# A change to a kernel

A Trainium2 kernel in Tile. Each change is traced through the code before it is run; then its result is given, and at the end why.

## The reference

~~~python
import jax, jax.numpy as jnp
from jax import lax
import numpy as np
D_MODEL = 1024
BATCH = 1
SEQ = 1024
DEPTH = 1
N_META = 16
CHUNK = 64
META_PAD = (-N_META) % CHUNK
DN_HEADS = 8
DN_DK = 128
DN_DV = 128
DN_QK = DN_HEADS * DN_DK
DN_VW = DN_HEADS * DN_DV
DN_CONV = 5
SC_WIDTH = 1024
SC_CONV = 3
D_FF = -(-8 * D_MODEL // (3 * 256)) * 256
RMS_EPS = 1e-6
L2_EPS = 1e-6
SPLIT_SIZES = [DN_QK, DN_QK, DN_VW, DN_VW, 2 * DN_HEADS, 2 * DN_HEADS,
               SC_WIDTH, SC_WIDTH, SC_WIDTH, D_MODEL, D_MODEL]
W_IN_COLS = sum(SPLIT_SIZES)
SPLIT_POINTS = list(np.cumsum(SPLIT_SIZES)[:-1].tolist())
kernel_name = "hybrid_deltanet_shortconv_encoder"
def rmsnorm(x, w):
    xf = x.astype(jnp.float32)
    y = xf * lax.rsqrt(jnp.mean(xf * xf, axis=-1, keepdims=True) + RMS_EPS)
    return (y * w.astype(jnp.float32)).astype(x.dtype)
def l2norm(t):
    return t * lax.rsqrt(jnp.sum(t * t, axis=-1, keepdims=True) + L2_EPS)
def depthwise_conv_centred(x, w):
    K, C = w.shape
    r = K // 2
    return lax.conv_general_dilated(
        x, w[:, None, :].astype(x.dtype), window_strides=(1,), padding=[(r, r)],
        dimension_numbers=("NWC", "WIO", "NWC"), feature_group_count=C)
def chunk_gated_delta_rule(q, k, v, g, beta):
    Bsz, T, H, dk = q.shape
    dv = v.shape[-1]
    N = T // CHUNK
    def chunks(t):
        return t.reshape(Bsz, N, CHUNK, H, t.shape[-1]).transpose(0, 1, 3, 2, 4)
    q, k, v = chunks(q), chunks(k), chunks(v)
    g = g.reshape(Bsz, N, CHUNK, H).transpose(0, 1, 3, 2)
    beta = beta.reshape(Bsz, N, CHUNK, H).transpose(0, 1, 3, 2)
    g = jnp.cumsum(g, axis=-1)
    tri = jnp.tril(jnp.ones((CHUNK, CHUNK), dtype=bool))
    strict = jnp.tril(jnp.ones((CHUNK, CHUNK), dtype=bool), -1)
    decay = jnp.exp(jnp.where(tri, g[..., :, None] - g[..., None, :], -jnp.inf))
    kk = jnp.einsum("bnhid,bnhjd->bnhij", k, k)
    lmat = jnp.where(strict, beta[..., :, None] * kk * decay, 0.0)
    a = lmat + jnp.eye(CHUNK, dtype=lmat.dtype)
    rhs = jnp.concatenate([v * beta[..., None], k * (beta * jnp.exp(g))[..., None]], axis=-1)
    sol = lax.linalg.triangular_solve(a, rhs, left_side=True, lower=True, unit_diagonal=True)
    u, w = sol[..., :dv], sol[..., dv:]
    qk = jnp.einsum("bnhid,bnhjd->bnhij", q, k) * decay
    q_dec = q * jnp.exp(g)[..., None]
    g_last = g[..., -1]
    k_dec = k * jnp.exp(g_last[..., None] - g)[..., None]
    xs = tuple(jnp.moveaxis(t, 1, 0) for t in (qk, q_dec, k_dec, u, w, jnp.exp(g_last)))
    def step(S, inp):
        qk_c, qd_c, kd_c, u_c, w_c, gl_c = inp
        v_new = u_c - jnp.einsum("bhcd,bhde->bhce", w_c, S)
        o_c = (jnp.einsum("bhcd,bhde->bhce", qd_c, S)
               + jnp.einsum("bhij,bhje->bhie", qk_c, v_new))
        S = S * gl_c[..., None, None] + jnp.einsum("bhcd,bhce->bhde", kd_c, v_new)
        return S, o_c
    S0 = jnp.zeros((Bsz, H, dk, dv), jnp.float32)
    _, o = lax.scan(step, S0, xs)
    return o.transpose(1, 0, 3, 2, 4).reshape(Bsz, T, H, dv)
def gated_deltanet_bidir(q, k, v, z, b_raw, a_raw, conv_w, A_log, dt_bias, norm_w):
    Bsz, L, _ = q.shape
    f32 = jnp.float32
    qkv = jax.nn.silu(depthwise_conv_centred(jnp.concatenate([q, k, v], axis=-1), conv_w)).astype(f32)
    qc, kc, vc = jnp.split(qkv, [DN_QK, 2 * DN_QK], axis=-1)
    qc = l2norm(qc.reshape(Bsz, L, DN_HEADS, DN_DK)) * (DN_DK ** -0.5)
    kc = l2norm(kc.reshape(Bsz, L, DN_HEADS, DN_DK))
    vc = vc.reshape(Bsz, L, DN_HEADS, DN_DV)
    beta = jax.nn.sigmoid(b_raw.astype(f32)).reshape(Bsz, L, 2, DN_HEADS)
    g = -jnp.exp(A_log.astype(f32)) * jax.nn.softplus(
        a_raw.astype(f32).reshape(Bsz, L, 2, DN_HEADS) + dt_bias.astype(f32))
    def pad(t):
        return jnp.pad(t, [(0, 0), (META_PAD, 0)] + [(0, 0)] * (t.ndim - 2))
    qp, kp, vp, bp, gp = pad(qc), pad(kc), pad(vc), pad(beta), pad(g)
    o_fwd = chunk_gated_delta_rule(qp, kp, vp, gp[:, :, 0], bp[:, :, 0])
    def flip(t):
        return jnp.flip(t, axis=1)
    o_bwd = flip(chunk_gated_delta_rule(flip(qp), flip(kp), flip(vp), flip(gp[:, :, 1]), flip(bp[:, :, 1])))
    o = (o_fwd + o_bwd)[:, META_PAD:]
    o = o * lax.rsqrt(jnp.mean(o * o, axis=-1, keepdims=True) + RMS_EPS) * norm_w.astype(f32)
    o = o * jax.nn.silu(z.reshape(Bsz, L, DN_HEADS, DN_DV).astype(f32))
    return o.reshape(Bsz, L, DN_VW).astype(z.dtype)
def setup_inputs(seed: int = 0) -> dict:
    key = jax.random.key(seed)
    ks = jax.random.split(key, 20)
    f32 = jnp.float32
    def nrm(k, shape, scale):
        return jax.random.normal(k, shape, f32) * scale
    x = jax.random.normal(ks[0], (BATCH, SEQ, D_MODEL), f32)
    meta_tokens = nrm(ks[1], (N_META, D_MODEL), 1.0)
    norm1_w = 1.0 + nrm(ks[2], (DEPTH, D_MODEL), 0.02)
    w_in = nrm(ks[3], (DEPTH, D_MODEL, W_IN_COLS), D_MODEL ** -0.5)
    dn_conv_w = nrm(ks[4], (DEPTH, DN_CONV, DN_QK * 2 + DN_VW), DN_CONV ** -0.5)
    A_log = jnp.log(jax.random.uniform(ks[5], (DEPTH, 2, DN_HEADS), f32, 1.0, 16.0))
    dt = jnp.exp(jax.random.uniform(ks[6], (DEPTH, 2, DN_HEADS), f32, np.log(1e-3), np.log(1e-1)))
    dt_bias = dt + jnp.log(-jnp.expm1(-dt))
    dn_norm_w = 1.0 + nrm(ks[7], (DEPTH, DN_DV), 0.02)
    sc_conv_w = nrm(ks[8], (DEPTH, SC_CONV, SC_WIDTH), SC_CONV ** -0.5)
    w_branch_dn = nrm(ks[9], (DEPTH, DN_VW, D_MODEL), DN_VW ** -0.5)
    w_branch_sc = nrm(ks[10], (DEPTH, SC_WIDTH, D_MODEL), SC_WIDTH ** -0.5)
    w_out = nrm(ks[11], (DEPTH, D_MODEL, D_MODEL), D_MODEL ** -0.5)
    norm2_w = 1.0 + nrm(ks[12], (DEPTH, D_MODEL), 0.02)
    w_gate_up = nrm(ks[13], (DEPTH, D_MODEL, 2 * D_FF), D_MODEL ** -0.5)
    w_down = nrm(ks[14], (DEPTH, D_FF, D_MODEL), D_FF ** -0.5)
    final_norm_w = 1.0 + nrm(ks[15], (D_MODEL,), 0.02)
    return {"x": x, "meta_tokens": meta_tokens, "norm1_w": norm1_w, "w_in": w_in,
            "dn_conv_w": dn_conv_w, "A_log": A_log, "dt_bias": dt_bias, "dn_norm_w": dn_norm_w,
            "sc_conv_w": sc_conv_w, "w_branch_dn": w_branch_dn, "w_branch_sc": w_branch_sc,
            "w_out": w_out, "norm2_w": norm2_w, "w_gate_up": w_gate_up, "w_down": w_down,
            "final_norm_w": final_norm_w}
def reference(x, meta_tokens, norm1_w, w_in, dn_conv_w, A_log, dt_bias, dn_norm_w,
              sc_conv_w, w_branch_dn, w_branch_sc, w_out, norm2_w, w_gate_up, w_down,
              final_norm_w):
    Bsz = x.shape[0]
    meta = jnp.broadcast_to(meta_tokens[None].astype(x.dtype), (Bsz, N_META, x.shape[-1]))
    h_res = jnp.concatenate([meta, x], axis=1)
    for l in range(DEPTH):
        h = rmsnorm(h_res, norm1_w[l])
        proj = h @ w_in[l]
        (q, k, v, z, b_raw, a_raw, sc_b, sc_c, sc_x, gate_a, gate_b) = jnp.split(proj, SPLIT_POINTS, axis=-1)
        o_dn = gated_deltanet_bidir(q, k, v, z, b_raw, a_raw, dn_conv_w[l], A_log[l], dt_bias[l], dn_norm_w[l])
        y_a = o_dn @ w_branch_dn[l]
        y_b = (sc_b * depthwise_conv_centred(sc_c * sc_x, sc_conv_w[l])) @ w_branch_sc[l]
        merged = jax.nn.sigmoid(gate_a) * y_a + jax.nn.sigmoid(gate_b) * y_b
        h_res = h_res + merged @ w_out[l]
        h2 = rmsnorm(h_res, norm2_w[l])
        gu = h2 @ w_gate_up[l]
        h_res = h_res + (jax.nn.silu(gu[..., :D_FF]) * gu[..., D_FF:]) @ w_down[l]
    out = rmsnorm(h_res, final_norm_w)
    return out[:, N_META:]
_drawn_inputs = setup_inputs
def setup_inputs(seed=0):
    import zlib
    import numpy as np
    out = dict(_drawn_inputs(seed))
    spreads = {}
    factors = {'meta_tokens': 3.73,
     'norm1_w': 2.724,
     'dn_norm_w': 29.639,
     'norm2_w': 13.373,
     'final_norm_w': 8.189}
    for name, (base, spread) in spreads.items():
        noise = np.random.default_rng([zlib.crc32(name.encode()), seed]).standard_normal(out[name].shape)
        drawn = base * np.exp(spread * noise) if base else spread * noise
        out[name] = __import__('jax').numpy.asarray(drawn.astype(out[name].dtype))
    for name, factor in factors.items():
        out[name] = (out[name] * factor).astype(out[name].dtype)
    return out
~~~

## The kernel

This version passes the check below. Parts that the changes do not touch are left out, as marked.

~~~python
from contextlib import ExitStack
import concourse.bass as bass
import concourse.tile as tile
from concourse import mybir
from concourse.masks import make_identity
from concourse._compat import with_exitstack
F32 = mybir.dt.float32
F32R = mybir.dt.float32r
I32 = mybir.dt.int32
AF = mybir.ActivationFunctionType
ALU = mybir.AluOpType
PSUM = bass.MemoryType.PSUM
DRAM = bass.MemoryType.DRAM
P = 128
D = 1024
KT = 8
SEQ = 1024
META = 16
L = SEQ + META
C0 = 48
LP = C0 + L
H = 8
NC = 8
# ... lines 24 to 27 left out
OQ, OK, OV, OZ, OBA, OSB, OSC, OSX, OGA, OGB = (
    0, 1024, 2048, 3072, 4096, 4128, 5152, 6176, 7200, 8224)
class Clock:
    def __init__(self):
        self.T = {e: 0.0 for e in ("pe", "dve", "act", "pool", "sp")}
        self.end = dict(self.T)
        self.seen, self.tags, self.free = {}, {}, {}
        self.table, self.ring, self.stalls = 0, 0.0, 0.0
    def region(self, ap):
        t, a = ap.tensor, ap.ap
        key = t.name
        if key not in self.seen:
# ... lines 40 to 51 left out
        p, lo = divmod(ap.offset, a[0][0])
        return key, p, p + a[0][1], lo, lo + 1 + sum(s * (n - 1) for s, n in a[1:])
    def known(self, ap, write=False, e=None):
        key, p0, p1, lo, hi = self.region(ap)
        t = self.free.get(key, 0.0) if write else 0.0
        for r in self.seen[key]:
            if r[0] < p1 and p0 < r[1] and r[2] < hi and lo < r[3]:
                t = max(t, 0.0 if e == "pe" == r[6] else r[4], r[5] if write or ap.space == PSUM and e != r[6] else 0.0)
        return t
    def note(self, ap, write, end, e):
        key, p0, p1, lo, hi = self.region(ap)
# ... lines 63 to 117 left out
    def did(self, e, op, a, kw):
        aps = [x for x in a if hasattr(x, "tensor") and hasattr(x, "ap")]
# ... lines 120 to 125 left out
        ready = max([self.known(x, False, e) for x in ins] + [self.known(x, True, e) for x in outs])
        if e == "sp":
# ... lines 128 to 144 left out
            end = land + 100
        else:
# ... lines 147 to 157 left out
            end = start + took
        self.end[e] = end
# ... lines 160 to 165 left out
        self.engine, self.name, self.clock = engine, name, clock
# ... lines 167 to 178 left out
def encoder_layer(ctx: ExitStack, tc: tile.TileContext, x, meta, norm1_w, w_in,
                  dn_conv_w, A_log, dt_bias, dn_norm_w, sc_conv_w, w_bdn, w_bsc,
                  w_out, norm2_w, w_gu, w_down, final_w, out):
    clock = Clock()
    nc = Engines(tc.nc, clock)
    x, out = x[0], out[0]
    w_in, w_bdn, w_bsc, w_out, w_gu, w_down = (
# ... lines 186 to 188 left out
    wp = ctx.enter_context(tc.tile_pool(name="wp", bufs=2))
    ap_ = ctx.enter_context(tc.tile_pool(name="ap", bufs=1))
    ps = ctx.enter_context(tc.tile_pool(name="ps", bufs=3, space=PSUM))
    dr = ctx.enter_context(tc.tile_pool(name="dr", bufs=1, space=DRAM))
    cnt = {"n": 0}
    def uid(s):
        cnt["n"] += 1
        return f"{s}_{cnt['n']}"
    def s4(n=1024):
        return tp.tile([P, 1024], F32, tag="s4", name=uid("s4"), bufs=4)[:, :n]
# ... lines 199 to 205 left out
        lock["bank"] = ps.tile([P, 512], F32, tag="v", name=uid("pv"), bufs=1)
        return lock["bank"]
    rot = {"i": 0, "later": False}
    def psany():
        rot["i"] += 1
        return (psm, psm, psm, psd, psd, pss, pss, psv)[rot["i"] % 8]()
# ... lines 212 to 214 left out
    def transpose(dst, src, n=P):
        nc.tensor.transpose(dst, src, ident[:n, :n])
    def split(hi, lo, src):
        nc.scalar.copy(hi, src)
        nc.vector.tensor_tensor(out=lo, in0=src, in1=hi.bitcast(F32), op=ALU.subtract)
# ... lines 220 to 223 left out
        return pool.tile(shape, F32, tag=tag, name=uid("raw"), bufs=1)
# ... lines 225 to 228 left out
    def wload(src, c0, n=P):
        wh, wl, raw = staged([P, KT, P])
# ... lines 231 to 233 left out
    def wrows(src, r0):
        wh, wl, raw = staged([P, KT * P])
# ... lines 236 to 238 left out
    def dense(po, w, xx, t0, n, m=P):
        wh, wl = w
        xh, xl = xx
        for k in range(KT):
            xhk, xlk = xh[k], xl[k]
            mm(po[:m, :n], wh[:, k, :m], xhk[:, t0:t0 + n], start=(k == 0), stop=False)
            mm(po[:m, :n], wh[:, k, :m], xlk[:, t0:t0 + n], start=False, stop=False)
            mm(po[:m, :n], wl[:, k, :m], xhk[:, t0:t0 + n], start=False, stop=(k == KT - 1))
    minus_half = keep.tile([P, 9], F32, name="minus_half")
    nc.gpsimd.memset(minus_half, -0.5)
    def rsqrt(y, a, plus=None):
# ... lines 250 to 259 left out
    def sub(out, a, b):
        nc.vector.tensor_tensor(out=out, in0=a, in1=b, op=ALU.subtract)
    def norm_T(t, rs, hn):
# ... lines 263 to 281 left out
        b22, t1, t2, t3 = (m[:, :, c] for m in m32)
# ... lines 283 to 287 left out
    def turn_T2(c):
        b21h, b21l = (m[:, :, c].bitcast(F32) for m in mov["B21"])
        t2 = m32[2][:, :, c]
        sub(t2, b21h, t2)
        nc.vector.tensor_tensor(out=t2, in0=t2, in1=b21l, op=ALU.add)
    p_d = [dr.tile([P, SEQ], F32, name=f"p_d{i}") for i in range(KT)]
    yc_d = [dr.tile([P, SEQ], F32, name=f"yc_d{i}") for i in range(KT)]
    ta_d = [dr.tile([P, SEQ], F32, name=f"ta_d{i}") for i in range(KT)]
    tb_d = [dr.tile([P, SEQ], F32, name=f"tb_d{i}") for i in range(KT)]
    z_d = [dr.tile([P, SEQ], F32, name=f"z_d{i}") for i in range(H)]
    o_d = [dr.tile([P, SEQ], F32, name=f"o_d{i}") for i in range(KT)]
    xn_d = [dr.tile([P, D], F32, name=f"xn_d{i}") for i in range(KT)]
    cols = keep.tile([P, 25], F32, name="cols")
    def low(shape, dtype=F32R):
        return [ap_.tile([P, n, *shape], dtype, tag=f"al{i}", name=uid("al")) for i, n in enumerate((4, 2, 2))]
    def eighths(tiles):
        return [t[:, i] for t in tiles for i in range(t.shape[1])]
    low_tiles = low([LP])
    high_tiles = [ap_.tile([P, 4, LP], F32R, tag=f"ah{i}", name=f"hTh{i}") for i in range(2)]
    hx = eighths(high_tiles), eighths(low_tiles)
    ph1 = ctx.enter_context(ExitStack())
    c1 = ph1.enter_context(tc.tile_pool(name="c1", bufs=1))
    d1 = ph1.enter_context(tc.tile_pool(name="d1", bufs=1))
    HALF = ((0, 520), (520, 520))
    QCH = ((0, 336), (336, 320), (656, 384))
    QUERY = ((14, 322), *QCH[1:])
# ... lines 314 to 320 stand in the diff
        return on("dve")
# ... lines 322 to 328 stand in the diff
        def step(self):
            t0 = T["dve"]
            r = next(self.gen, "end")
            if r == "end":
                self.done = True
            else:
                self.ready = r
            return T["dve"] - max(t0, T["pe"])
    lanes = {"conv": [], "short": [], "fs": [], "norm": []}
    spent = {"conv": 0.0, "short": 0.0, "fs": 0.0, "norm": 0.0}
    def enqueue(lane, gen):
        j = Job(gen)
        if not lanes[lane]:
            spent[lane] = max(spent[lane], min(spent.values()))
        lanes[lane].append(j)
        return j
    def force(job):
        lock["forced"] = True
        for q in lanes.values():
            if job in q:
                while not job.done:
                    while not q[0].done:
                        q[0].step()
                    q.pop(0)
        lock["forced"] = False
    WEIGHT = {"conv": 1.0, "short": 1.0, "fs": 4.0, "norm": 0.1}
    rest = []
    t_h = {n: dr.tile([P, 4, 512], F32, name=f"sum_{n}") for n in ("T1", "T2", "T3", "T4")}
    def block_sums():
        a, b = (d1.tile([P, 2, L], F32, tag="kq", name=uid("tt"), bufs=3).rearrange("p a t -> p (a t)")[:, :2048]
                .rearrange("p (k t) -> p k t", k=4) for _ in range(2))
        first = slice(C0 + META, C0 + META + 512)
        second = slice(C0 + META + 512, C0 + META + 1024)
# ... lines 362 to 403 left out
    def dense_steps(po, w, xx, t0, n, sweep=False):
# ... lines 405 to 408 left out
        if sweep:
            order.sort(key=lambda e: e[1])
        for i, (k, j) in enumerate(order):
# ... lines 412 to 417 left out
    def later(t, f):
        late.append((t, f))
        if not rot["later"]:
            run_late(True)
    def run_late(flush=False):
        while late and (flush or late[0][0] <= T["pe"]):
            late.pop(0)[1]()
    raws = []
    def row_buffer():
        if len(raws) >= 3:
            force(raws[-3])
        return d1.tile([P, 1044], F32, tag="ra", name=uid("ra"), bufs=3)
    held_halves = set()
    next_half = [0]
    def free_halves():
# ... lines 433 to 439 stand in the diff
        if hold:
            held_halves.add(i)
            return t, i
        return t
    def conv_job(raw, dst, col, st_, first):
        for h0, hn in ((first, 520 - first), HALF[1]):
            acc = dst[:, h0:h0 + hn]
            while st_["rows"] < h0 + hn + 4:
                yield max(T["pe"], T["dve"]) + 300
            yield after(raw[:, h0:h0 + hn + 4], acc)
            for t in (0, 1, 3, 4):
                nc.vector.scalar_tensor_tensor(out=acc, in0=raw[:, h0 + t:h0 + t + hn], scalar=wc[:, t, col:col + 1],
# ... lines 452 to 459 left out
    def u_qkv(h, i, w):
        st_ = heads[h]
        col = (8 + h, h, 16 + h)[i]
        raw = None
        sub = {"rows": 0}
        for ci, (t0, n) in enumerate(QUERY if i == 1 else QCH):
            po = psm()
            yield from dense_steps(po, w, hx, t0, n, sweep=(h == i == ci == 0))
            if raw is None:
# ... lines 469 to 474 left out
                dst = (st_["kq"][:, 0], st_["kq"][:, 1], st_["vT"])[i]
                raw = row_buffer()
# ... lines 477 to 479 left out
            def evict(raw=raw, dst=dst, po=po, t0=t0, n=n, ci=ci):
# ... lines 481 to 484 left out
            if ci == 1:
                job = enqueue("conv", conv_job(raw, dst, col, sub, META if i == 1 else 0))
                raws.append(job)
        key = ("tk", "tq", "tv")[i]
        def watch():
            return job.done
        st_[key] = watch
    def short_job(cx, j):
        for i in range(2):
            while not free_halves():
                yield T["pe"] + 200
            yc, held = half_buffer(True)
# ... lines 497 to 505 left out
            nc.sync.dma_start(yc_d[j][:, 512 * i:512 * i + 512], yc[:, :512])
            held_halves.discard(held)
    def u_short(j, i, w):
        st_ = shorts[j]
        if i < 2:
            for t0, n in ((14, 322), (336, 320), (656, 384)):
                po = psm()
                yield from dense_steps(po, w, hx, t0, n)
                if "cx" not in st_:
                    st_["cx"] = row_buffer()
                    nc.gpsimd.memset(st_["cx"][:, 1026:1028], 0.0)
                    raws.append(Job(iter(())))
                sl = st_["cx"][:, t0 - 14:t0 - 14 + n]
                def evict(sl=sl, po=po, n=n):
                    if i == 0:
                        nc.scalar.copy(sl, po[:, :n])
                    else:
                        nc.vector.tensor_tensor(out=sl, in0=po[:, :n], in1=sl, op=ALU.mult)
                later(pe(), evict)
            if i == 1:
                run_late(True)
                st_["job"] = enqueue("short", short_job(st_["cx"], j))
                raws[st_["ri"]] = st_["job"]
# ... lines 529 to 535 stand in the diff
                    T["pe"] += 100
                    yield
                yc, held = half_buffer(True)
                nc.sync.dma_start(yc, yc_d[j][:, 512 * i2:512 * i2 + 512])
                po = psm()
                yield from dense_steps(po, w, hx, META + 512 * i2, 512)
                def evict(yc=yc, held=held, po=po, i2=i2):
                    nc.vector.tensor_tensor(out=yc, in0=po, in1=yc, op=ALU.mult)
                    nc.sync.dma_start(p_d[j][:, 512 * i2:512 * i2 + 512], yc)
                    held_halves.discard(held)
                later(pe(), evict)
    def u_z(h, w):
        for i in range(2):
            po = psm()
            yield from dense_steps(po, w, hx, META + 512 * i, 512)
            def evict(po=po, i=i):
# ... lines 552 to 555 left out
            later(pe(), evict)
    def cs(c):
        return slice(META + c * P, META + (c + 1) * P)
    B = lambda b: slice(32 * b, 32 * b + 32)
# ... lines 560 to 614 left out
    def g_norm(h, st_):
# ... lines 616 to 624 left out
        def square(src, dst, p=P):
# ... lines 626 to 628 left out
        def tok(c2):
# ... lines 630 to 639 left out
        nxt = tok(0)
# ... lines 641 to 649 left out
        for c2 in range(4):
            pt, t = nxt
            if c2 < 3:
                nxt = tok(c2 + 1)
# ... lines 654 to 683 left out
        ready = lambda c: (c, 0) in st_["exp"] and (c, 1) in st_["exp"]
# ... lines 685 to 722 left out
    def g_inv(h, st_):
        NP = st_["NP"]
        yield from take("inv")
        E = psv().rearrange("p (d c i) -> p d c i", d=2, c=NC)
# ... lines 727 to 745 left out
        job = enqueue("fs", fs_job(h, fN, fP))
        while not job.done:
            yield T["pe"] + 100
        XT = dn.tile([P, 2, 512], F32, tag="fN", name=uid("XT"))
# ... lines 750 to 759 left out
        pairs = ((0, 0, 1), (0, 2, 3), (1, 1, 0), (1, 3, 2))
        T2 = dn.tile([P, NC, 32], F32, tag="T2", name=uid("T2"))
# ... lines 762 to 793 left out
        lo, hi = slice(0, 64), slice(64, 128)
        T3 = XT[:, 0].rearrange("p (c i) -> p c i", c=NC)
# ... lines 796 to 831 left out
    def g_scan(h, st_):
# ... lines 833 to 841 left out
        O = st_["O"] = dn.tile([P, NC, P], F32, tag="o", name=uid("o"), bufs=2)
        oacc = [O[:, c] for c in range(NC)]
        bank = newbank()
# ... lines 845 to 856 left out
        for i in range(NC):
# ... lines 858 to 861 left out
            b1 = newbank()
# ... lines 863 to 877 left out
            b2 = newbank()
# ... lines 879 to 898 left out
            t2 = pe()
# ... lines 900 to 915 left out
            for d in range(2):
                c = cd[d]
                eg = eG[:, c, hd[d]:hd[d] + 1]
                first = c not in seen
# ... lines 920 to 937 left out
    def g_out(h, st_):
# ... lines 939 to 950 left out
        job = enqueue("norm", norm())
# ... lines 952 to 954 left out
        while not heads[h].get("z"):
            yield T["pe"] + 300
        for c4 in range(2):
            oT = O[:, 4 * c4:4 * c4 + 4]
# ... lines 959 to 961 left out
            yield clock.known(z_, True)
            nc.sync.dma_start(z_, z_d[h][:, c4 * 512:(c4 + 1) * 512])
            for c in range(4):
                nc.scalar.activation(oacc[4 * c4 + c], oacc[4 * c4 + c], AF.Copy, scale=y[:, 4 * c4 + c:4 * c4 + c + 1])
                t = A()
            scaled_heads += c4
# ... lines 968 to 970 left out
            for c in range(4):
                transpose(pt[:, c], oacc[4 * c4 + c])
            yield max(pe(), after(z_))
            nc.vector.scalar_tensor_tensor(out=oT, in0=pt, scalar=cols[:, 24:25], in1=z_.rearrange("p (c t) -> p c t", c=4),
                                           op0=ALU.mult, op1=ALU.mult)
# ... lines 976 to 982 stand in the diff
    qkv_units = [(off + h * P, lambda w, h=h, i=i: u_qkv(h, i, w), h, i)
# ... lines 984 to 992 stand in the diff
    def qkv_ok():
        h, i = qkv_units[0][2:]
        return h < near + 3 and (i < 2 or h < nscan + 2)
    def pick():
        mid = fill_units and fill_units[0][3] == 1
        if qkv_units and qkv_ok() and not (mid and qkv_units[0][3] == 2):
            u = qkv_units.pop(0)
        elif fill_units:
            u = fill_units.pop(0)
# ... lines 1002 to 1008 stand in the diff
        if not must and clock.known(u[1][0][:, k] if i % 2 else u[2]) > max(T["pe"], T[("act", "dve")[i % 2]]):
            return
        u[3][0] = i + 1
        if i % 2:
            nc.vector.tensor_tensor(out=u[1][1][:, k], in0=u[2][:, k], in1=u[1][0][:, k].bitcast(F32), op=ALU.subtract)
            V()
        else:
            nc.scalar.copy(u[1][0][:, k], u[2][:, k])
            A()
    def start_streams():
        nonlocal ndec, nnorm, nmeta, ninv, nvals, nscan, nout
        h = ndec
        if h < H and h < freed + 3 and not decs and (h < 2 or "steps" in heads[h - 2]):
            decs.append([g_decay(h, heads[h]), T["dve"] + HOP, h])
            ndec += 1
        h = nnorm
        if h < H and ndec and h < scaled_heads + 3 and not norms and all(k in heads[h] and heads[h][k]() for k in ("tk", "tq")):
            norms.append([g_norm(h, heads[h]), T["dve"] + HOP, h])
            nnorm += 1
        h = nmeta
        if h < H and not metas and heads[h].get("Nm_done") and (h < 2 or "steps" in heads[h - 2]):
            metas.append([g_meta(h, heads[h]), T["dve"] + HOP, h])
# ... lines 1031 to 1069 left out
    with tc.tile_pool(name="st", bufs=1) as st:
# ... lines 1071 to 1077 left out
        rows = st.tile([P, 2, P], F32, name="rows")
# ... lines 1079 to 1113 left out
        def highs(t):
            for g in range(2):
                bank, h_, _, p = part(t, g)
                nc.scalar.copy(h_, bank[:, :, :p])
        def lows(t, g):
            bank, h_, cols_, p = part(t, g)
# ... lines 1120 to 1231 left out
        for _ in gen0:
# ... lines 1233 to 1238 left out
        for _ in gen1:
# ... lines 1240 to 1244 left out
    def g_gates():
# ... lines 1246 to 1302 left out
        for d in range(2):
# ... lines 1304 to 1316 left out
            pr = psd()
# ... lines 1318 to 1335 left out
    dn = ph1.enter_context(tc.tile_pool(name="dn", bufs=1))
# ... lines 1337 to 1353 left out
        nc.gpsimd.tensor_scalar(out=U2[d][h0:h0 + 64], in0=U[d][h0:h0 + 64], scalar1=-1.0, scalar2=None, op0=ALU.add)
        nc.gpsimd.tensor_copy(U2[d][oth:oth + 64], U[d][oth:oth + 64])
        nc.gpsimd.tensor_scalar(out=mask2[:, d], in0=U[d], scalar1=-1.0, scalar2=-NEG, op0=ALU.add, op1=ALU.mult)
    meta_inv = [dn.tile([P, P], F32, name=f"meta_inv{i}") for i in range(2)]
    for m_ in meta_inv:
        nc.gpsimd.memset(m_, 0.0)
# ... lines 1360 to 1370 stand in the diff
            pump()
            T["pe"] += 100
            ahead.append(pick())
            continue
        for k in range(u[3][0], 4):
            split_part(u, k)
# ... lines 1377 to 1382 stand in the diff
                split_part(ahead[0], ahead[0][3][0], False)
            run_streams()
            pump()
    run_late(True)
# ... lines 1387 to 1394 stand in the diff
        return tp.tile(shape, dtype, tag=tag, name=uid(tag))
    mg = [None, None]
    lo, hi = slice(0, 512), slice(512, 1024)
    halves = (lo, hi)
    add = lambda out, a, b: nc.vector.tensor_tensor(out=out, in0=a, in1=b, op=ALU.add)
    slots = {"b0": tp, "b1": tp, "b2": tp, "b3": tp, "mB": tp, "mA": tp, "al0": ap_, "ah0": ap_, "ah1": ap_}
    def pair(tag):
        return slots[tag].tile([P, 4, D], F32, tag=tag, name=uid("pair"))
    def block(dst, w, r, c):
        nc.sync.dma_start(dst, w[512 * c:512 * c + 512, halves[r]].rearrange("(k p) n -> p k n", p=P))
    def by_two(f, out, a, b):
        for k in (slice(0, 2), slice(2, 4)):
            f(out[:, k], a[:, k], b[:, k])
    ring = [(tp, ("raw0", "raw1")), (wp, ("wh", "wl")), (wp, ("raw0", "raw1")), (wp, ("wh", "wl"))]
# ... lines 1409 to 1424 stand in the diff
            if n == 7:
                if then:
                    ready.append(halved(then[0]["A"], 0, then[1]))
# ... lines 1428 to 1434 stand in the diff
            for f in between[n][0]:
                f()
# ... lines 1437 to 1443 stand in the diff
                        mm(bank[t], a[:, c], b, start=fresh, stop=first and k == 3 and j == 2,
                           skip_group_check=not first)
                split_next(n, k)
                for f in between[n][1 + k]:
# ... lines 1448 to 1454 stand in the diff
                elif n == 2:
                    u2s = keep_
                else:
                    p5s = keep_
            elif n == 6:
                evict(1, tok[0], bank, None)
            else:
                evict(*((0, tok[0], bank, p1s), (1, tok[1], bank, p5s), (0, tok[1], bank, u2s))[(1, 4, 5).index(n)])
    def p_block(dst, kh, half):
        for k in range(4):
# ... lines 1465 to 1497 stand in the diff
    def states(r, half):
        c = slice(C0 + META + 512 * half, C0 + META + 512 * half + 512)
        return lambda k: tuple(x[4 * r + k][:, c] for x in hx)
    def pieces(n=4):
        return [t[:, halves[i]] for t in (s4() for _ in range(n // 2)) for i in range(2)]
    def evict_gate(dst):
        def evict(r, half, bank, plus):
            for t in range(4):
                if plus is None:
                    if t % 2 == 0:
                        two = pieces(2)
                    x_ = two[t % 2]
                    nc.scalar.activation(x_, bank[t], AF.Tanh, scale=0.5)
                else:
                    x_ = plus[t]
                    add(x_, bank[t], x_)
# ... lines 1514 to 1546 stand in the diff
        block(PG[:, :, lo], w_bsc, 1, 1)
    def gate_half(src, j, half, ths):
        if j % 2 == 0:
            ths.append(s4())
        th = ths[-1][:, halves[j % 2]]
        nc.sync.dma_start(th, src[j][:, halves[half]])
        return th
    def evict_sc(r, half, bank, plus):
        ths = []
        for t in range(4):
            th = gate_half(tb_d, 4 * r + t, half, ths)
            if mg[r] is None:
                mg[r] = big(("mA", "mB")[r], [P, 4, SEQ], F32)
            x_ = bank[t]
            if plus is not None:
                x_ = plus[t]
                add(x_, bank[t], x_)
            nc.vector.scalar_tensor_tensor(out=mg[r][:, t, halves[half]], in0=th, scalar=1.0, in1=x_,
                                           op0=ALU.add, op1=ALU.mult)
    def evict_dn(r, half, bank, plus):
        ths = []
        for t in range(4):
            th = gate_half(ta_d, 4 * r + t, half, ths)
            x_ = bank[t]
            if plus is not None:
                x_ = plus[t]
                add(x_, bank[t], x_)
            nc.vector.scalar_tensor_tensor(out=th, in0=th, scalar=1.0, in1=x_, op0=ALU.add, op1=ALU.mult)
            m_ = mg[r][:, t, halves[half]]
            add(m_, m_, th)
    def o_block(key, kh, half):
        for k in range(4):
            nc.sync.dma_start(dn_[key][:, k, hi], o_d[4 * kh + k][:, halves[half]])
    w_part = lambda key, r, c: block(dn_[key][:, :, lo], w_bdn, r, c)
    none = [[], [], [], [], []]
    during_sc = [
        [[sc_late], [], [], [], []],
        [[lambda: (new(dn_, "A", "b0"), w_part("A", 0, 0), o_block("A", 0, 1))],
         [lambda: by_two(sub, L_(sc, "F"), L_(sc, "B"), L_(sc, "C"))], [],
         [lambda: by_two(sub, R_(sc, "G"), R_(sc, "B"), R_(sc, "C"))], []],
        [[lambda: (new(dn_, "F", "al0"), o_block("F", 1, 0))],
         [lambda: (new(dn_, "E", "b1"), w_part("E", 1, 0), o_block("E", 0, 0))], [], [], []],
        [[lambda: (new(dn_, "C", "b3"), w_part("C", 1, 1))], [lambda: by_two(sub, L_(dn_, "E"), L_(dn_, "A"), L_(dn_, "E"))], [],
         [lambda: by_two(sub, R_(dn_, "E"), R_(dn_, "F"), R_(dn_, "E"))], []],
        [[], [lambda: by_two(add, R_(dn_, "C"), R_(dn_, "E"), R_(dn_, "A"))], [],
# ... lines 1592 to 1598 stand in the diff
    def wo_row(j):
        raw = s4(D)
        nc.sync.dma_start(raw, w_out[j * P:j * P + P, :])
        split(*(t[:, j % 4] for t in wo[j // 4]), raw)
    out_tiles = []
    def out_tile():
        t = len(out_tiles)
        mh, ml = wtiles([P, KT, P])
        for i in range(2):
            split(mh[:, 4 * i:4 * i + 4], ml[:, 4 * i:4 * i + 4], mg[i][:, :, t * P:(t + 1) * P])
        out_tiles.append((mh, ml))
    during_dn = [
        [[lambda: (new(dn_, "G", "ah1"), w_part("G", 1, 1))], [lambda: by_two(add, L_(dn_, "D"), L_(dn_, "C"), L_(dn_, "A"))], [],
         [lambda: by_two(sub, R_(dn_, "D"), R_(dn_, "F"), R_(dn_, "C"))], []],
        [[], [lambda: by_two(sub, L_(dn_, "F"), L_(dn_, "B"), L_(dn_, "C"))], [],
         [lambda: by_two(sub, R_(dn_, "G"), R_(dn_, "B"), R_(dn_, "C"))], []],
        none,
        [[lambda: wo_tiles(0, ("b0", "b3"))], [lambda: wo_row(0)], [lambda: wo_row(1)], [lambda: wo_row(2)], []],
# ... lines 1617 to 1625 stand in the diff
    mov = {n: (b_hl[i][:, 0], b_hl[i][:, 1]) for i, n in enumerate(("B11", "B21"))}
    m_ = low([2, 512], F32)
    m32 = [m_[0][:, 0:2], m_[0][:, 2:4], m_[1], m_[2]]
    m32 = [m.rearrange("p k i c -> p (k i) c") for m in m32]
    for t in range(KT):
        if t:
            out_tile()
        mh, ml = out_tiles[t]
        xr = s4(D)
        nc.sync.dma_start(xr, x[t * P:(t + 1) * P])
        for n in range(2):
            po = psany()
            sl = slice(512 * n, 512 * n + 512)
# ... lines 1639 to 1644 left out
        hn = s4(D)
        last = t == KT - 1
        if last:
# ... lines 1648 to 1662 left out
        spare.extend(rawtile([P, KT, P]) for _ in range(0 if j else 2))
# ... lines 1664 to 1694 left out
        po = psany()
        product(po, A_["A11"], "B11")
        nc.scalar.copy(p1, po)
        po = psany()
# ... lines 1699 to 1721 left out
    def load_raw(a, b, k):
        raw = rawtile([P, D])
# ... lines 1724 to 1726 left out
    def operands(a, b, k):
        nonlocal step, rings, early
        if step < 2:
            h_, l_ = wtiles([P, D])
        elif step < 4:
            if early is None:
                early = big("mB", [P, 4, D])
            h_, l_ = (early[:, 2 * (step - 2) + i] for i in range(2))
        else:
            if rings is None:
                rings = eighths([ap_.tile([P, 4, D], F32R, tag=f"ah{i}", name=f"ring_h{i}") for i in range(2)]), eighths(low([D]))
            h_, l_ = (r[step % 8] for r in rings)
# ... lines 1739 to 1763 left out
    p1_2 = [tp.tile([P, 512], F32, tag="t2", name=uid("t2"), bufs=2) for _ in range(2)]
# ... lines 1765 to 1788 left out
            a11, a21 = (tp.tile([P, 512], F32, tag="t2", name=uid("t2"), bufs=2) for _ in range(2))
# ... lines 1790 to 1821 left out
    rows = [s4(D) for _ in range(4)] + [rows2[:, t] for t in range(4)]
# ... lines 1823 to 1827 left out
    def tile_step(bank, hl, t, first, last):
        h_, l_ = hl
# ... lines 1830 to 1857 left out
    def half_step(hl, i, first, last):
        h_, l_ = hl
        c, qh = slice(3 * P, 4 * P), slice(512 + 256 * i, 768 + 256 * i)
        po = (bank_x[3], bank_y[3])[i][:, quarters[i]]
# ... lines 1862 to 1880 left out
    for n, (a, b, bank) in enumerate((("A11", "B11", bank_x), ("A12", "B21", bank_y), ("S2", "T2", bank_x), ("S1", "T1", bank_y),
                                      ("S3", "T3", bank_x), ("S4", "B22", bank_y), ("A22", "T4", bank_x))):
# ... lines 1883 to 1919 left out
def kernel(**inputs):
# ... lines 1921 to 1926 left out
    for name in _INS:
        a = _np.ascontiguousarray(inputs[name])
        arrays[f"in_{name}_dram"] = a
        args.append(nc.dram_tensor(f"in_{name}_dram", a.shape, mybir.dt.from_np(a.dtype), kind="ExternalInput").ap())
    args.append(nc.dram_tensor("out_0_dram", (1, SEQ, D), F32, kind="ExternalOutput").ap())
# ... lines 1932 to 1935 left out
~~~

## The check

Each version is built for the chip and then run in the instruction-level simulator with its race detector on. The run must end, and the outputs must be finite and agree with the reference within bounds. A version can fail by a data race, a semaphore race, a deadlock, NaN or inf, wrong values, a read of memory that it has not written, or a refusal by the build. The simulator fills memory that was never written with NaN and refuses most reads of bytes that still belong to an earlier tile. Tile gives a tile its slot at its first write; tiles of one tag take their slots in the order in which the code first writes them, while other ready work may be reordered; a deadlock over slots is found when the kernel is built. The race detector takes semaphore waits and drains, with what follows from them, as order. Queue order serves between TensorE's matmuls and transposes, except in the row-tile case below; on another engine it does not order a compute instruction's write after an earlier compute instruction's read, whatever the distance. It also counts as data races, when nothing orders them, two engines on one PSUM bank and 32-partition quadrant, reads included; two matmuls from different row tiles of one tiling mode into one bank and quadrant; and two Pool instructions in which different Q7 cores both read or both write the same 16 partitions, the cores being counted from each operand's start partition. A wait on an engine's compute instruction covers its earlier compute instructions. Most reads of SBUF or PSUM bytes last written under another tensor's name are refused, padding included.

## Change 1, to the kernel above

~~~diff
--- before.py
+++ after.py
@@ -314,7 +314,7 @@
     HOP, DEP = 150, 127
     T = clock.T
     def on(e):
-        return clock.end[e] + 495
+        return clock.end[e] + 445
     def pe():
         return clock.end["pe"] + 25
     def V():
@@ -322,7 +322,7 @@
     def A():
         return on("act")
     def after(*aps):
-        return max(clock.known(x) for x in aps) + 495
+        return max(clock.known(x) for x in aps) + 445
     class Job:
         def __init__(self, gen):
             self.gen, self.ready, self.done, self.spent = gen, T["pe"], False, 0.0
@@ -433,7 +433,7 @@
         return [i for i in (next_half[0], 1 - next_half[0]) if i not in held_halves]
     def half_buffer(hold=False):
         if not free_halves():
-            force(shorts[-1]["job"])
+            force(next(s["job"] for s in shorts[6::-1] if "job" in s))
         i = free_halves()[0]
         next_half[0] = 1 - i
         t = d1.tile([P, 512], F32, tag=f"rb{i}", name=uid("rb"), bufs=1)
@@ -529,7 +529,7 @@
             else:
                 st_["ri"] = len(raws) - 1
         else:
-            force(shorts[-1]["job"])
+            force(st_["job"])
             run_late(True)
             for i2 in range(2):
                 while not free_halves():
@@ -976,7 +976,8 @@
             t = V()
             held_halves.discard(held)
             lock["scan"] = None
-            nc.sync.dma_start(o_d[h][:, c4 * 512:(c4 + 1) * 512].rearrange("p (c t) -> p c t", c=4), oT)
+            queue = nc.sync if h < H - 1 else tc.nc.scalar
+            queue.dma_start(o_d[h][:, c4 * 512:(c4 + 1) * 512].rearrange("p (c t) -> p c t", c=4), oT)
             yield t
     heads = [dict() for _ in range(H)]
     shorts = [dict() for _ in range(8)]
@@ -984,9 +985,11 @@
                  for h in range(H) for i, off in enumerate((OK, OQ, OV))]
     fill_units = [(OZ + h * P, lambda w, h=h: u_z(h, w), None, None) for h in range(H)]
     fill_units += [(off + j * P, lambda w, j=j, i=i: u_short(j, i, w), None, i)
-                   for j in range(8) for i, off in enumerate((OSC, OSX))]
-    fill_units += [(OSB + j * P, lambda w, j=j: u_short(j, 2, w), None, None) for j in range(7)]
-    fill_units.append((OSB + 7 * P, None, None, None))
+                   for j in (3, 7, 0, 1, 2, 4, 5, 6) for i, off in enumerate((OSC, OSX))]
+    for at, j in ((-4, 7), (-8, 3)):
+        fill_units.insert(at, (OSB + j * P, lambda w, j=j: u_short(j, 2, w), None, None))
+    fill_units += [(i, None, None, None) for i in range(4)]
+    second = []
     NEAR = 1
     done = freed = near = scaled_heads = 0
     decs, norms, metas, invs, vals, scans, outs = [], [], [], [], [], [], []
@@ -1002,7 +1005,14 @@
         else:
             return None
         raw = rawtile([P, KT, P])
-        nc.sync.dma_start(raw, w_in[:, u[0]:u[0] + P].rearrange("(k p) c -> p k c", p=P))
+        if u[1] is None:
+            rows = raw.rearrange("p (r c) n -> p r (c n)", r=2)
+            nc.sync.dma_start(rows, w_in[2 * P * u[0]:2 * P * (u[0] + 1), OGB:OGB + 512].rearrange("(r p) n -> p r n", p=P))
+            if u[0] > 1:
+                second.extend(rows[:, r] for r in range(2))
+                return None
+        else:
+            nc.sync.dma_start(raw, w_in[:, u[0]:u[0] + P].rearrange("(k p) c -> p k c", p=P))
         return [u, None, raw, [0]]
     def split_part(u, i, must=True):
         k = slice(4 * (i // 2), 4 * (i // 2) + 4)
@@ -1360,11 +1370,9 @@
     SPL = 4
     rot["later"] = True
     decs.append([g_gates(), T["pe"], None])
-    cover = None
+    ready = []
     while done < H or qkv_units or fill_units or any(ahead):
         u = ahead.pop(0)
-        if u and u[0][1] is None:
-            cover, u = u, None
         if u is None:
             run_late()
             run_streams()
@@ -1377,6 +1385,9 @@
         if ahead[0]:
             ahead[0][1] = wtiles([P, KT, P])
         ahead.append(pick())
+        if u[0][1] is None:
+            ready.extend(tuple(t.rearrange("p (r c) n -> p r (c n)", r=2)[:, r] for t in u[1]) for r in range(2))
+            continue
         for n_, _ in enumerate(u[0][1](u[1])):
             run_late()
             if ahead[0] and n_ >= SPL and ahead[0][3][0] < 4 and n_ % 2 == 0:
@@ -1384,11 +1395,12 @@
             run_streams()
             pump()
     run_late(True)
+    for q in lanes.values():
+        if q:
+            force(q[-1])
     for g in rest:
         for _ in g:
             pass
-    for k in range(cover[3][0], 4):
-        split_part(cover, k)
     ph1.close()
     tp = ctx.enter_context(tc.tile_pool(name="tp", bufs=1))
     def big(tag, shape, dtype=F32R):
@@ -1409,16 +1421,15 @@
     steps_done = 0
     def halved(pr, k, n):
         nonlocal steps_done
-        pool, tags = ring[steps_done % 4]
+        pool, tags = ring[(1, 1, 0, 1)[steps_done] if steps_done < 4 else (2, 0, 1, 3)[steps_done % 4]]
         steps_done += 1
         h_, l_ = (pool.tile([P, D], F32R, tag=g, name=uid(g), bufs=2 if g[0] == "w" else 1) for g in tags)
-        split(h_[:, :n], l_[:, :n], pr[:, k, :n])
+        split(h_[:, :n], l_[:, :n], pr[k] if isinstance(pr, list) else pr[:, k, :n])
         return h_, l_
     def snap(n):
         keep_ = ap_.tile([P, 4, 512], F32, tag=("al1", None, "al2", "al1")[n], name=uid("snap"))
         return [keep_[:, t] for t in range(4)]
-    ready = []
-    def seven(pairs, X, Y, tok, evict, between, moving={}, snap=snap, last_first=False, then=None):
+    def seven(pairs, X, Y, tok, evict, between, moving={}, snap=snap, last_first=False, then=None, tiles=4):
         p1s = u2s = p5s = None
         def split_next(n, k):
             n, k = n + (k == 3), (k + 1) % 4
@@ -1428,7 +1439,7 @@
                 return
             key = "ABCDEFG"[n]
             if not ready:
-                ready.extend(halved(pairs[key], q, 512 if key in moving else D)
+                ready.extend(halved(pairs.get(key + '_', pairs[key]), q, 512 if key in moving else D)
                              for q in (range(4) if last_first and n == 6 else (k,)))
         for n, (key, bank, first) in enumerate((("A", X, True), ("B", Y, True), ("C", X, False), ("D", Y, True),
                                                 ("E", X, False), ("F", Y, False), ("G", X, False))):
@@ -1437,7 +1448,7 @@
             for k in range(4):
                 h_, l_ = ready.pop(0) if ready else halved(pairs[key], k, 512 if key in moving else D)
                 bh, bl = moving[key](k) if key in moving else (h_[:, hi], l_[:, hi])
-                for t in range(4):
+                for t in range(tiles):
                     c = slice(t * P, t * P + P)
                     for j, (a, b) in enumerate(((h_, bh), (h_, bl), (l_, bh))):
                         fresh = first and k == j == 0
@@ -1448,7 +1459,7 @@
                     f()
             if n in (0, 2, 3):
                 keep_ = snap(n)
-                for t in range(4):
+                for t in range(tiles):
                     nc.scalar.copy(keep_[t], bank[t])
                 if n == 0:
                     p1s = keep_
@@ -1465,33 +1476,27 @@
             nc.sync.dma_start(dst[:, k], p_d[4 * kh + k][:, halves[half]])
     L_ = lambda d, key: d[key][:, :, lo]
     R_ = lambda d, key: d[key][:, :, hi]
-    w_gate = {"a": w_in[:, OGA:OGA + D], "b": w_in[:, OGB:OGB + D]}
+    w_gate = [w_in[:, o:o + D] for o in (OGB, OSB, OGA)]
     gb = {k: pair(t) for k, t in zip("ABCDEG", ("b0", "b1", "b2", "b3", "mB", "mA"))}
     gb["F"] = gb["B"]
-    ga, sc, dn_ = {}, {}, {}
+    gs, ga, sc, dn_ = {}, {}, {}, {}
     def t_block(d, key, n):
         nc.sync.dma_start(R_(d, key), t_h[n])
     def g_block(d, key, r, c):
-        block(L_(d, key), w_gate["b" if d is gb else "a"], r, c)
+        block(L_(d, key), w_gate[0 if d is gb else 1 if d is gs else 2], r, c)
     def new(d, key, tag):
         d[key] = pair(tag)
-    front = [
-        lambda: (g_block(gb, "A", 0, 0), g_block(gb, "E", 1, 0)),
-        lambda: (g_block(gb, "C", 1, 1), g_block(gb, "B", 0, 1), t_block(gb, "C", "T2")),
-        lambda: (by_two(sub, L_(gb, "E"), L_(gb, "A"), L_(gb, "E")), t_block(gb, "D", "T1"), t_block(gb, "E", "T3")),
-        lambda: (by_two(sub, L_(gb, "C"), L_(gb, "C"), L_(gb, "E")), by_two(add, L_(gb, "D"), L_(gb, "C"), L_(gb, "A")),
-                 g_block(gb, "G", 1, 1), t_block(gb, "G", "T4"))]
-    front.pop(0)()
-    yc = s4(SEQ)
-    nc.sync.dma_start(yc, yc_d[7])
-    for i in range(2):
-        po = psany()
-        dense(po, cover[1], hx, C0 + META + 512 * i, 512)
-        nc.vector.tensor_tensor(out=yc[:, halves[i]], in0=po, in1=yc[:, halves[i]], op=ALU.mult)
-        front.pop(0)()
-    nc.sync.dma_start(p_d[7], yc)
-    for f in front:
-        f()
+    for half in range(2):
+        for key, r in (("A", 0), ("E", 1), ("C", 1)):
+            rows = slice(512 * (key == "C") + 256 * half, 512 * (key == "C") + 256 * half + 256)
+            nc.sync.dma_start(gb[key][:, 2 * half:2 * half + 2, lo], w_gate[0][rows, halves[r]].rearrange("(k p) n -> p k n", p=P))
+        nc.sync.dma_start(gb["C"][:, 2 * half:2 * half + 2, hi], t_h["T2"][:, 2 * half:2 * half + 2])
+    t_block(gb, "D", "T1")
+    t_block(gb, "E", "T3")
+    g_block(gb, "G", 1, 1)
+    t_block(gb, "G", "T4")
+    g_block(gb, "B", 0, 1)
+    gb["B_"] = second
     raw_slots.extend((tp, f"raw{i}") for i in range(2))
     bank_m = [psm(), psm(), psm(), psd()]
     bank_d = [psd(), pss(), pss(), psv()]
@@ -1514,33 +1519,54 @@
                     nc.scalar.activation(x_, x_, AF.Tanh, scale=0.5)
                 nc.sync.dma_start(dst[4 * r + t][:, halves[half]], x_)
         return evict
-    during_gb = [
-        [[], [], [], [], []],
-        [[lambda: (new(ga, "A", "b0"), g_block(ga, "A", 0, 0))], [], [], [], []],
-        [[], [lambda: by_two(sub, L_(gb, "F"), L_(gb, "B"), L_(gb, "C"))], [], [], []],
-        [[lambda: (new(ga, "E", "b2"), g_block(ga, "E", 1, 0), t_block(ga, "E", "T3"))], [], [], [], []],
-        [[lambda: (new(ga, "C", "b3"), g_block(ga, "C", 1, 1), t_block(ga, "C", "T2"))], [],
-         [lambda: by_two(sub, L_(ga, "E"), L_(ga, "A"), L_(ga, "E"))], [], []],
-        [[lambda: (new(ga, "D", "mB"), t_block(ga, "D", "T1"))], [], [],
-         [lambda: by_two(sub, L_(ga, "C"), L_(ga, "C"), L_(ga, "E"))], []],
-        [[lambda: (new(ga, "B", "b1"), g_block(ga, "B", 0, 1), ga.update(F=ga["B"]))], [],
-         [lambda: by_two(add, L_(ga, "D"), L_(ga, "C"), L_(ga, "A"))], [], []]]
+    def evict_sb(r, half, bank, plus):
+        for t in range(3):
+            y_ = tp.tile([P, 512], F32, tag="t2", name=uid("t2"), bufs=2)
+            nc.sync.dma_start(y_, yc_d[4 * r + t][:, halves[half]])
+            if plus is None:
+                x_ = y_
+                nc.vector.tensor_tensor(out=x_, in0=bank[t], in1=y_, op=ALU.mult)
+            else:
+                x_ = plus[t]
+                add(x_, bank[t], x_)
+                nc.vector.tensor_tensor(out=x_, in0=x_, in1=y_, op=ALU.mult)
+            nc.sync.dma_start(p_d[4 * r + t][:, halves[half]], x_)
+    def sums_of(d):
+        return (lambda: by_two(sub, L_(d, "F"), L_(d, "B"), L_(d, "C")), lambda: by_two(sub, L_(d, "E"), L_(d, "A"), L_(d, "E")),
+                lambda: by_two(sub, L_(d, "C"), L_(d, "C"), L_(d, "E")), lambda: by_two(add, L_(d, "D"), L_(d, "C"), L_(d, "A")))
+    def during(d, nxt):
+        f_f, f_e, f_c, f_d = sums_of(d)
+        half = lambda i: [lambda: sub(L_(d, "E")[:, 2 * i:2 * i + 2], L_(d, "A")[:, 2 * i:2 * i + 2], L_(d, "E")[:, 2 * i:2 * i + 2])]
+        then_c = lambda i: [lambda: sub(L_(d, "C")[:, 2 * i:2 * i + 2], L_(d, "C")[:, 2 * i:2 * i + 2], L_(d, "E")[:, 2 * i:2 * i + 2])]
+        n_f, n_e, n_c, n_d = sums_of(nxt)
+        new_a = [lambda: (new(nxt, "A", "b0"), g_block(nxt, "A", 0, 0))]
+        new_e = [lambda: (new(nxt, "E", "b2"), g_block(nxt, "E", 1, 0), t_block(nxt, "E", "T3"))]
+        first = d is gb
+        last = [] if first else [lambda: (new(d, "G", "mA"), g_block(d, "G", 1, 1), t_block(d, "G", "T4"))]
+        return [
+            [last, [], [], [], []],
+            [[], [], half(0), then_c(0), []] if first else [[], [f_d], [], [], []],
+            [[], half(1) + then_c(1), [f_d], [], []] if first else [new_a, [f_f], [], [], []],
+            [new_a + new_e if first else new_e, [], [], [], []],
+            [[lambda: (new(nxt, "C", "b3"), g_block(nxt, "C", 1, 1), t_block(nxt, "C", "T2"))], [f_f] if first else [], [n_e], [], []],
+            [[lambda: (new(nxt, "D", "mB"), t_block(nxt, "D", "T1"))], [], [], [n_c], []],
+            [[lambda: (new(nxt, "B", "b1"), g_block(nxt, "B", 0, 1), nxt.update(F=nxt["B"]))], [], [], [], []]]
+    f_e, f_c, f_d = sums_of(sc)[1:]
     during_ga = [
         [[lambda: (new(ga, "G", "mA"), g_block(ga, "G", 1, 1), t_block(ga, "G", "T4"))], [], [], [], []],
-        [[lambda: (new(sc, "A", "b0"), block(L_(sc, "A"), w_bsc, 0, 0), p_block(R_(sc, "A"), 0, 0))], [], [], [], []],
-        [[], [lambda: by_two(sub, L_(ga, "F"), L_(ga, "B"), L_(ga, "C"))], [], [], []],
+        [[], [sums_of(ga)[3]], [], [], []],
+        [[lambda: (new(sc, "A", "b0"), block(L_(sc, "A"), w_bsc, 0, 0), p_block(R_(sc, "A"), 0, 0))], [sums_of(ga)[0]], [], [], []],
         [[lambda: (new(sc, "E", "b2"), block(L_(sc, "E"), w_bsc, 1, 0), p_block(R_(sc, "E"), 0, 1))], [], [], [], []],
-        [[lambda: (new(sc, "C", "b3"), block(L_(sc, "C"), w_bsc, 1, 1), p_block(R_(sc, "C"), 1, 1))], [],
-         [lambda: by_two(sub, L_(sc, "E"), L_(sc, "A"), L_(sc, "E"))], [], []],
+        [[lambda: (new(sc, "C", "b3"), block(L_(sc, "C"), w_bsc, 1, 1), p_block(R_(sc, "C"), 1, 1))], [], [f_e], [], []],
         [[lambda: new(sc, "D", "mB")], [lambda: by_two(sub, R_(sc, "D"), R_(sc, "E"), R_(sc, "A"))],
-         [lambda: by_two(sub, R_(sc, "E"), R_(sc, "C"), R_(sc, "E"))],
-         [lambda: by_two(sub, L_(sc, "C"), L_(sc, "C"), L_(sc, "E"))], []],
+         [lambda: by_two(sub, R_(sc, "E"), R_(sc, "C"), R_(sc, "E"))], [f_c], []],
         [[lambda: (new(sc, "B", "b1"), block(L_(sc, "B"), w_bsc, 0, 1), p_block(R_(sc, "B"), 1, 0))],
-         [lambda: by_two(add, R_(sc, "C"), R_(sc, "E"), R_(sc, "A"))],
-         [lambda: by_two(add, L_(sc, "D"), L_(sc, "C"), L_(sc, "A"))], [], []]]
-    for d, X, Y, dst, during, then in ((gb, bank_m, bank_d, tb_d, during_gb, (ga, 512)), (ga, bank_d, bank_m, ta_d, during_ga, (sc, D))):
-        seven(d, X, Y, (0, 1), evict_gate(dst), during, {"A": states(0, 0), "B": states(1, 0), "F": states(1, 1)},
-              lambda n: pieces(), then=then)
+         [lambda: by_two(add, R_(sc, "C"), R_(sc, "E"), R_(sc, "A"))], [f_d], [], []]]
+    gate_moving = {"A": states(0, 0), "B": states(1, 0), "F": states(1, 1)}
+    for d, X, Y, ev, hooks, then, n in ((gb, bank_m, bank_d, evict_gate(tb_d), during(gb, gs), (gs, 512), 4),
+                                        (gs, bank_d, bank_m, evict_sb, during(gs, ga), (ga, 512), 3),
+                                        (ga, bank_m, bank_d, evict_gate(ta_d), during_ga, (sc, D), 4)):
+        seven(d, X, Y, (0, 1), ev, hooks, gate_moving, lambda n: pieces(), then=then, tiles=n)
     def sc_late():
         PF, PG = sc["F"], sc["G"] = pair("ah0"), pair("ah1")
         p_block(PF[:, :, hi], 1, 1)
@@ -1592,7 +1618,7 @@
          [lambda: by_two(sub, L_(dn_, "C"), L_(dn_, "C"), L_(dn_, "E"))], []],
         [[lambda: (new(dn_, "B", "b2"), w_part("B", 0, 1), o_block("B", 1, 1))], [], [], [], []],
         [[lambda: new(dn_, "D", "ah0")], [], [], [], []]]
-    seven(sc, bank_m, bank_d, (0, 1), evict_sc, during_sc, then=(dn_, D))
+    seven(sc, bank_d, bank_m, (0, 1), evict_sc, during_sc, then=(dn_, D))
     wo = {}
     def wo_tiles(g, tags):
         wo[g] = [big(t, [P, 4, D]) for t in tags]
@@ -1617,9 +1643,9 @@
         [[], [lambda: wo_row(3)], [lambda: wo_tiles(1, ("b2", "b1"))], [lambda: wo_row(4)], []],
         none,
         [[out_tile, lambda: wo_row(5)], [], [lambda: wo_row(6)], [lambda: wo_row(7)], []]]
-    seven(dn_, bank_d, bank_m, (1, 0), evict_dn, during_dn, last_first=True)
+    seven(dn_, bank_m, bank_d, (1, 0), evict_dn, during_dn, last_first=True)
     woh, wol = ([wo[j // 4][i][:, j % 4] for j in range(KT)] for i in range(2))
-    rot["i"] = 7
+    rot["i"] = 4
     wrow = big("w2", [P, D], F32)
     nc.sync.dma_start(wrow, norm2_w[0:1, :].broadcast_to([P, D]))
     b_hl = [ap_.tile([P, 2, 4, 512], F32R, tag=f"ah{i}", name=f"b_hl{i}") for i in range(2)]
~~~

### Trace

1. Hunks in order.
- `on`, `after`: 495 becomes 445; clock model only.
- `half_buffer`, `u_short`: a different "short" job is forced.
- `g_out`: the `o_d[7]` store moves to the ScalarE DMA queue.
- `fill_units`: new order; OSB units only for j=3 and 7; four units with `u[1] is None`; list `second`.
- `pick`: those four load `OGB` rows into `rawtile` tiles; units 2 and 3 go to `second`.
- Main loop: `cover` removed, `ready` filled early, lanes forced at the end.
- `halved`: new ring order, list operand. `seven`: key `"B_"`, argument `tiles`.
- Front loads of `gb` rewritten; `gs` added; `evict_sb` uses tag `t2`, `yc_d`, `p_d`.
- Hooks regrouped; three gate calls; `bank_m`/`bank_d` swapped for `sc`, `dn_`; `rot["i"]` is 4.

2. Unit order. The 16 short units are C3,X3,C7,X7,C0..X6. `insert(-4)` puts SB7 at index 12, after X4. With 17 entries `insert(-8)` puts SB3 at index 9, after X2. Both follow their X unit, so `st_["job"]` exists and forcing it traces the `yc_d[j]` stores before the reload. `shorts[6::-1]` skips j=7, but job 7 precedes jobs 0..6 in the lane and `force` drains from `q[0]`; job 3 exists before job 7. The final lane forcing traces `yc_d[0,1,2,4,5,6]` before `ph1.close()`.

3. The `o_d[7]` store. A DMA from the ScalarE queue is a plain fp32 copy, legal under the Trainium skill, DMA: Bandwidth & Descriptors. Tile tracks `oT` and `o_d[7]` and generates the wait for `o_block`.

4. Early operands. `raw` is `[P, 8, 128]`; `rows` is `[P, 2, 512]`. Unit i loads rows 256i..256i+255 of columns `OGB:OGB+512`. Units 0 and 1 give rows 0..511, k=0..3, equal to `block(A, w, 0, 0)`. `gb["B"]` is `block(.., 0, 1)`, rows 512..1023, the same columns, which units 2 and 3 give as four `[P, 512]` views. `ready` holds four `(hi, lo)` pairs, popped at n=0, k=0..3; `h_[:, c]` spans 512 columns. `split_next` adds nothing while `ready` is filled, so `halved(second, 0, 512)` comes at n=0, k=3. `pairs.get("B_")` applies to `gb` alone.

5. Could those tiles lose their slots? Loop trips: U0 ahead gets `wtiles`; popping U0 allocates `wtiles` for U1 and picks U2 (None); popping U1 picks U3. Two `wh`/`wl` pairs are live with `bufs=2`, both from `wp`, which outlives `ph1`. U2's raw is allocated after U0's splits, U3's after U1's. The size of the `rawtile` ring is in lines left out; with two slots U2 and U3 each take a released one.

6. The ring in `halved`. Steps 0 and 1 (B0, B1) use `ring[1]`, `wh`/`wl`. B0 takes U0's slot, last read at n=0, k=1; B1 takes U1's, last read at k=3. Step 2 uses `tp` `raw0`/`raw1`. Step 3 uses `wh` after B0. Step 4 uses `ring[2]`, `wp` `raw0`/`raw1`, the likely home of `second`; its last reader is the split of step 3, traced earlier. From there the cycle is wp raw, tp raw, wh, wh: step 6 follows step 1, step 7 follows step 3, four distinct slots as before. No wait points backward.

7. Sums for `gb`. Loads: A=(0,0), E=(1,0), C rows 512.., columns hi = (1,1), both k halves; `T2` halves into C hi. At n=1, `half(0)` and `then_c(0)` make E=A−E, C=C−E for k 0..1. Does C0 split before them? `split_next(1,3)` for C0 comes at k=3; the hooks sit after k=1 and k=2. At n=2, `split_next(2,0)` splits C1, then `half(1)+then_c(1)` fix k 2..3, before C2 is split at k=1. `f_d` runs after k=1, writing all of D lo before D0 at k=3. The formulas match the removed `front`.

8. Slot reuse. `new_a` (b0) sits at n=3 for `gb`, after `f_d` read A at n=2. `new_e` takes b2, which is `gb["C"]`, `zip` order A,B,C,D,E,G = b0,b1,b2,b3,mB,mA. But `f_f` = B − C, reading `gb["C"]`, moved to n=4, after `new(gs,"E","b2")` and its DMA traced at n=3. Does this read a stale tile? `gb["C"]` remains a live tile object; its release depends on all accessors, so the `gs` E load waits for `f_f`.

9. Is that wait a cycle? The sync queue holds the E load and `T3`, then at n=4 C into b3 (after `gb["D"]` splits at n=3). `f_f` needs `gb["B"]`, loaded at the front, and `gb["C"]`. The VectorE work before it is splits of D and E0, E1, all from tiles loaded earlier. The splits write wh or raw slots freed by matmuls on banks evicted at n=1 or snapped at n=2, 3 into `s4` pieces. `s4` has four slots: p1s two (freed by n=1 stores, queued before the E load), u2s two, p5s two at n=3 on the p1s slots. None depends on a DMA behind the E load. `n_e`, which reads the new E, follows `f_f`. The chain resolves; F0 is split at n=4, k=3, after `f_f`.

10. Correction of scope for `gs`: its tags are A b0, E b2, C b3, D mB, B b1, G mA. `f_d` at n=1 reads C, A; `new_a` b0 at n=2 follows it. `f_f` at n=2 reads B, C. At n=3 `new_e` takes b2, which is `gs["E"]`, whose splits come at n=3 k=3 and n=4. The `during_ga` of the kernel above had this same shape, but the test is made here: the load waits on E3's split at n=4, k=2, and `n_e` is the hook after `split_next(4,1)`, which splits E2. `n_e` reads new E, and is traced on VectorE before the E3 split. In strict trace order that is a cycle. Tile orders by priority and allocates slots in its scheduler; `n_e` is not ready until the slot frees, so the E3 split is ordered first. In the kernel above, which passes, the hooks `new(sc,"E","b2")` at n=3 and the sub at n=4, index 2, put the identical dependence on `ga["E"]` in b2, showing that ready work is reordered here. `new_c` b3 at n=4 follows `gs["C"]`; mB at n=5 follows D; b1 at n=6 follows F's splits at n=5.

11. `tiles=3`. Left columns 0..383 of each half give feature tiles 0..2 and 4..6; 3 and 7 come from step 2, so all `p_d` are written. `OSB+512r+128t` matches `yc_d[4r+t]`. Snap writes pieces 0..2; the fourth is never read. `p_block` for `sc` A reads `p_d[0..3]` half 0 at `ga` n=2, after `gs` finished. Each VectorE op in `evict_sb` has one PSUM input. Tag `t2` keeps its shape and `bufs=2`; it already exists in `tp`, so no space grows. `y_` loads wait only on earlier multiplies.

12. Banks. X alternates m, d, m, d, m; each call starts both banks with `first`. `gs` leaves `bank[3]` untouched. `dn_` ends with X=`bank_m`, so `rot["i"]=4` makes the next `psany` index 5, `pss`, in `bank_d`, evicted at n=5. The tiles of these tags stay tracked by Tile.

13. Weighing. Values, shapes and writers all check. The riskiest access is `f_f` reading `gb["C"]` after b2 is re-tagged, closed by the release depending on `f_f` and the acyclic chain in step 9. Remaining risk is a slot deadlock from the changed unit order or `second` holding raw slots, decided partly in lines left out. The forecast is a pass.

Verdict before the run: it passes the check (chance of passing: 72 in 100).

### Result

The version passed the check. It also gave the right result on a Trainium2 chip.

## Why change 1 passed

A near version produced NaN or inf:

~~~text
NonfiniteError: yc_d6_91 has 65536 nan elements, 100%
~~~

From that version to this one:

~~~diff
--- before.py
+++ after.py
@@ -1396,4 +1396,7 @@
             pump()
     run_late(True)
+    for q in lanes.values():
+        if q:
+            force(q[-1])
     for g in rest:
         for _ in g:
~~~

The weakest place is the write of `yc_d`. `short_job` is a generator, so `nc.sync.dma_start(yc_d[j][:, 512 * i:512 * i + 512], yc[:, :512])` is emitted only when the job is stepped that far. The main loop ends on `done < H or qkv_units or fill_units or any(ahead)`, which does not look at `lanes`.

In the earlier passing kernel, the OSB units ran `force(shorts[-1]["job"])`. Job 7 was last in the lane, so that call drained it. Now OSB units remain only for j=3 and 7 and force their own jobs. Job 6 is enqueued last and has no such unit. `for q in lanes.values(): if q: force(q[-1])` steps it to the end before `ph1.close()`, so `evict_sb` loads written data.

The near version lacks those lines. `evict_sb` at r=1, t=2 loads `yc_d[6][:, halves[half]]`, 128 × 512 = 65536 elements. That matches "yc_d6_91 has 65536 nan elements, 100%". It is likely the second half, which `seven` reads first, at n=4.

The rule comes from the code: an unstepped job emits no store, so Tile has no write to order the load after. The message shows the simulator's NaN fill. No chip run of the near version is shown.

The trace in hindsight. The forecast was right. Step 2 decided it by naming the final lane forcing, though step 13 ranked `f_f` as riskiest.

Step 2 has three false claims:
- "SB3 at index 9, after X2": index 9 lies after C2, before X2.
- "job 7 precedes jobs 0..6": job 3 comes before job 7.
- "The final lane forcing traces `yc_d[0,1,2,4,5,6]`": `force(raws[-3])` in `row_buffer` has drained jobs 0, 1 and 2 by unit C6. The final forcing traces only what is left, job 6 at the end.

Step 2 also left `half_buffer` open. `shorts[6::-1]` can pick job 3 after it has left the lane, and `force` then does nothing.

Step 11 has two false claims as well. "`y_` loads wait only on earlier multiplies" fails at n=6: `plus` is None, `x_` is `y_`, and the third load also waits for the first tile's store to `p_d`. "Each VectorE op in `evict_sb` has one PSUM input" fails for the multiply of `x_` by `y_`, which has none; the limit of one still holds.

Steps 5 and 6 rested on the left-out `rawtile` lines. Step 10 rested on scheduler reordering and the hooks of the earlier passing kernel. The result settles these doubts, including the slot deadlock.

To carry over. When a change reorders or removes the units that force deferred generator jobs, find for each job the line that steps it to its end before its output is read. Check the job enqueued last first.
